# A change to a kernel

A Trainium2 kernel in raw Bass. Each change is traced through the code before it is run; then its result is given, and at the end why.

## The inputs

From the reference program:

~~~python
D_MODEL = 1024
BATCH = 1
SEQ = 512
DEPTH = 1
GRID_W = 64
CTX_LEN = 256
N_MIXERS = 4
D_FF = 4 * D_MODEL
N_MOD = 6
EPS = 1e-6
CONV_W = 3
HG_HEAD_DIM = 128
HG_HEADS = D_MODEL // HG_HEAD_DIM
HG_CHUNK = 32
S5_GROUP = 16
S5_GROUPS = D_MODEL // S5_GROUP
S5_STATE = 64
S5_DT_MIN = 1e-3
S5_DT_MAX = 1e-1
NA_HEADS = 16
NA_HEAD_DIM = D_MODEL // NA_HEADS
NA_ROWS = 8
NA_COLS = 16
NA_STRIP = 2 * NA_COLS
DEPTH_2 = 2
N_ATTN_HEADS = 8
HEAD_DIM = D_MODEL // 16
ATTN_DIM = N_ATTN_HEADS * HEAD_DIM
Q_BLOCK = 128
FORGET_BIAS_MEAN = 3.0
POOL_WINDOWS = (2, 4, 8, 16)
N_POOL_GROUPS = len(POOL_WINDOWS)
POOL_GROUP_DIM = D_MODEL // 8
POOL_DIM = N_POOL_GROUPS * POOL_GROUP_DIM
EVEN_IN_DIM = 3 * ATTN_DIM + N_ATTN_HEADS + POOL_DIM
EVEN_MIX_DIM = ATTN_DIM + POOL_DIM
CONV_DIM = D_MODEL
CONV_WIDTH = 31
D_FF_2 = 2816
FFN_CONV_WIDTH = 3
N_EVEN = (DEPTH_2 + 1) // 2
N_ODD = DEPTH_2 // 2
_drawn_inputs = setup_inputs
def setup_inputs(seed=0):
    out = dict(first_inputs(seed))
    for name, value in second_inputs(seed + 1).items():
        if name != "x":
            out[name + "_2"] = value
    return out
def setup_inputs(seed=0):
    import zlib
    import numpy as np
    out = dict(_drawn_inputs(seed))
    spreads = {}
    factors = {'norm_gains': 3.136,
     'even_q_norm_g_2': 6.268,
     'even_k_norm_g_2': 4.957,
     'odd_dw_b_2': 3.386,
     'odd_ln_b_2': 6.951,
     'ffn_conv_b_2': 3.341,
     'odd_norm_g_2': 3.405,
     'odd_ln_g_2': 3.218}
    for name, (base, spread) in spreads.items():
        noise = np.random.default_rng([zlib.crc32(name.encode()), seed]).standard_normal(out[name].shape)
        drawn = base * np.exp(spread * noise) if base else spread * noise
        out[name] = jnp.asarray(drawn.astype(out[name].dtype))
    for name, factor in factors.items():
        out[name] = (out[name] * factor).astype(out[name].dtype)
    return out
~~~

## The kernel

This version passes the check below. Parts that the changes do not touch are left out, as marked.

~~~python
from contextlib import ExitStack
import concourse.bass as bass
from concourse import mybir
F32 = mybir.dt.float32
F32R = mybir.dt.float32r
ALU = mybir.AluOpType
ACT = mybir.ActivationFunctionType
AX = mybir.AxisListType
ds = bass.ds
P = 128
T = 512
TB = T // P
D = 1024
DC = D // P
F1 = 4 * D
F2 = 2816
NG = F2 // P
HEADS, DH = 8, 64
WINDOWS = (2, 4, 8, 16)
WINDOW_STEPS = sum(w.bit_length() - 1 + w - 1 for w in WINDOWS)
TAPS = 31
PADU = TAPS - 1
TAPS_PE = (0, 2, 4, 4, 5, 6, 10, 10)
TAPS_ADD = (10, 11, 11, 10, 9, 8, 8, 8)
TAPS_EARLY = (10, 10, 10, 10, 10, 10, 9)
TAPS_AHEAD = 6
ADDS_AHEAD = (6, 8, 8, 7, 6, 5)
TAPS_DVE = tuple(TAPS - a - b for a, b in zip(TAPS_PE, TAPS_ADD))
RING = 6
POOL_SUMS = 4
EPS = 1e-6
UW = 256
MASKED = 1e30
LN_EXP, SILU, SIGMOID = "natural_log_exp_and_others", "silu_and_others", "sigmoid_and_others"
U_SCIN, U_SCOUT, U_MLP = 0, 12, 16
U_EVEN = U_MLP + 32
U_EOUT = U_EVEN + 8
U_PW1 = U_EOUT + 4 + 34
U_PW2 = U_PW1 + 8
U_FFN = (U_EOUT + 4, U_PW2 + 4)
U_END = U_FFN[1] + 34
GROUPS = ((0, 4, 8), (4, 4, 8), (8, 3, 6))
ROWS, TILE_ROWS = {}, []
for _names in ([("ada_b", 48), ("gains", 32), ("sc_conv", 24), ("c", 8)],
               [("even_norm", 8), ("odd_norm", 8), ("dw_b", 8), ("ln_g", 8), ("ln_b", 8),
# ... lines 46 to 57 left out
S_EPS, S_BF, S_CS, S_MOD, S_DUMP = 0, 1, 2, 10, 58
S_MN, S_RS, S_RR = 112, 120, 128
# ... lines 60 to 87 left out
def program(nc, i, out):
    ctx = ExitStack()
    with ctx:
# ... lines 91 to 99 left out
        HH = at("HH", 48, [P, 8, T], F32R)
# ... lines 101 to 112 left out
        XROW = at("XROW", 128, [P, TB, D])
        ARAW_2 = at("ARAW_2", 156.5, [P, 2, 8, UW])
        XSQ = [at("XSQ0", 188.5, [P, D]), at("XSQ1", 200.75, [P, D])]
# ... lines 116 to 119 left out
        MACC = at("MACC", 148.5, [P, 6 * D])
# ... lines 121 to 127 left out
        CV = at("CV", 148.5, [P, DC, T])
# ... lines 129 to 132 left out
        DG = at("DG", 172.5, [P, 2, max(TAPS_PE), P])
        PIVOT = at("PIVOT", 186.5, [P, T])
        C0H = at("C0H", 196.5, [P, T], F32R)
        CP = at("CP", 48, [P, 8, T])
# ... lines 137 to 144 left out
        TF = at("TF", 192.5, [P, 2, T])
# ... lines 146 to 148 left out
        R = at("R", 200.75, [P, T])
# ... lines 150 to 155 left out
        PS_ = ctx.enter_context(nc.psum_tensor("PSUM", [P, 8, T], F32))
# ... lines 157 to 159 left out
        TAP_BANKS, SUM_BANK, SQUARE_BANK = ((4, 5), (6, 7)), 4, 5
        def col(name, k=0, n=1):
            t, r = ROWS[name]
            return VCOL[:, ds(k + (TILE_COL[t] + r), n)] if not isinstance(k, int) else \
                VCOL[:, TILE_COL[t] + r + k:TILE_COL[t] + r + k + n]
# ... lines 165 to 214 left out
        n_q, n_s, n_p, n_b, n_1 = (sem("ln_" + x) for x in
                                   ("square", "sums_pe", "sums_pool", "squares_pool", "channel_sum"))
        n_d, n_v, n_l, n_r = (sem("ln_" + x) for x in ("mean_squared", "variance", "ln", "rsqrt"))
        n_c, n_t, n_a, n_h = (sem("ln_" + x) for x in ("centred", "scaled", "silu", "hi"))
# ... lines 219 to 222 left out
        def first_square(c):
            return MACC[:, 2 * D + c * T:2 * D + c * T + T]
# ... lines 225 to 238 left out
        def _(sp):
# ... lines 240 to 369 left out
            for b in range(TB):
                sp.wait_ge(s_ya, b + 1)
                sp.dma_start(out[0, b * P:b * P + P, 3 * UW:D], XROW[:, b, 3 * UW:D]).then_inc(s_out, 16)
            sp.wait_ge(s_out, 16 * (3 + TB))
        @block.gpsimd
        def _(pool):
# ... lines 376 to 434 left out
            def add_scaled(n):
                for k in range(1, TAPS_ADD[n]):
# ... lines 437 to 442 left out
                    pool.tensor_tensor(CP[:, n, :], CP[:, n, :], PRD[:, before % RING, :], ALU.add).then_inc(g_a, 1)
            def add_sums(n):
                pool.wait_ge(g_x, n + 1)
                pool.wait_ge(n_p, n - 1)
                pool.tensor_tensor(SQ[:, :], SQ[:, :], CV[:, n, :], ALU.add).then_inc(n_p, 1)
# ... lines 448 to 454 left out
            pool.tensor_tensor(CP[:, 0, :], CV[:, 0, :], PIVOT[:, :], ALU.add).then_inc(g_z, 1)
            pool.tensor_tensor(CV[:, 1, :], CV[:, 1, :], PIVOT[:, :], ALU.add).then_inc(g_z, 1)
            add_scaled(4)
            pool.wait_ge(g_z, 2)
            pool.tensor_tensor(SQ[:, :], CP[:, 0, :], CV[:, 1, :], ALU.add).then_inc(n_p, 1)
# ... lines 460 to 468 left out
        def _(act):
            def hi_half(u, j, half, kn=8):
# ... lines 471 to 476 left out
                act.activation(WH[:, j, a:b, :], RAW[:, j, a:b, :], ACT.Copy).then_inc(s_hi, 1)
# ... lines 478 to 480 left out
            def square(stat, m, src):
# ... lines 482 to 485 left out
                act.activation(TF[:, m % 2 if isinstance(m, int) else 0, :], src, ACT.Square).then_inc(s_sqr, 1)
            def m_at_least(m, n):
                return not isinstance(m, int) or m >= n
            def rms(stat, scale, bank=ST_BANK):
                act.wait_ge(s_ss, stat + 1)
                act.activation(R[:, :], PS_[:, bank, :], ACT.Ln, bias=sc_(S_EPS), scale=scale).then_inc(s_ln, 1)
                act.wait_ge(s_ln, stat + 1)
                act.activation(R[:, :], R[:, :], ACT.Exp, scale=-0.5).then_inc(s_r, 1)
            def split_shift(m, gs, sh, chunks=range(DC)):
                for c in chunks:
                    act.wait_ge(sp_t, 8 * m + c + 1)
                    act.activation(TF[:, c % 2, :], TA[:, c % 2, :], ACT.Identity, scale=sc_(gs + c),
                                   bias=sc_(sh + c)).then_inc(sp_y, 1)
                    act.wait_ge(sp_y, 8 * m + c + 1)
                    act.activation(XH[:, c, :], TF[:, c % 2, :], ACT.Copy).then_inc(sp_h, 1)
            def first_hi(i, units=range(FIRST)):
                for u in units:
# ... lines 503 to 507 left out
                    act.activation(hi, raw, ACT.Copy).then_inc(s_hi0, 1)
            def root_of_rows():
# ... lines 510 to 517 left out
                act.activation(sc_(S_RR, TB), sc_(S_RS, TB), ACT.Ln, bias=sc_(S_EPS), scale=1.0 / D).then_inc(s_ln, 1)
                act.wait_ge(s_ln, ST_X0 + 1)
                act.activation(sc_(S_RR, TB), sc_(S_RR, TB), ACT.Exp, scale=-0.5).then_inc(s_r, 1)
# ... lines 521 to 525 left out
            def split(m, gain, k):
                for c in range(DC):
                    act.wait_ge(sp_t, 8 * m + c + 1)
                    act.activation(XH[:, c, :], TA[:, c % 2, :], ACT.Copy, scale=col(gain, k + c)).then_inc(sp_h, 1)
            def split_unscaled(stat, c, gain, k):
                act.wait_ge(s_xu, 8 * stat + c + 1)
                act.activation(XH[:, c, :], X[:, c, :], ACT.Copy, scale=col(gain, k + c)).then_inc(sp_g, 1)
            act.wait_ge(s_ve, 1)
            act.activation(sc_(S_CS, 8), col("c", 0, 8), ACT.Silu).then_inc(s_cs, 1)
# ... lines 535 to 537 left out
            def high_first(c):
# ... lines 539 to 542 left out
                act.activation(TF[:, c % 2, :], TA[:, c % 2, :], ACT.Identity, scale=sc_(S_GS0 + c),
                               bias=sc_(S_MOD + c)).then_inc(sp_y, 1)
# ... lines 545 to 557 left out
            for u in range(12):
# ... lines 559 to 572 left out
                if u % 3 == 2:
                    for c in range(2):
                        n = 2 * step + c
                        act.wait_ge(c_g, n + 1)
                        act.activation(HH[:, n, :], TA[:, c, :], ACT.Copy).then_inc(c_h, 1)
            act.activation(PS_[:, S0_BANK, :], PS_[:, S0_BANK, :], ACT.Ln).then_inc(s_ms, 1)
            act.wait_ge(s_ms, 1)
            act.activation(PS_[:, S0_BANK, :], PS_[:, S0_BANK, :], ACT.Exp, scale=-2.0).then_inc(s_ms, 1)
            for u in range(12, 16):
# ... lines 582 to 588 left out
                for n in (2 * (u - 12), 2 * (u - 12) + 1):
                    if n >= 2:
                        act.wait_ge(x_sq, max(1, n - 2))
                    act.activation(gated_square(n), Y[:, n, :], ACT.Square, scale=sc_(S_MG0 + n)).then_inc(x_q, 1)
# ... lines 593 to 596 left out
            act.activation(SQ[:, :], TF[:, 0, :], ACT.Ln, scale=1.0 / D).then_inc(s_ln, 1)
            act.wait_ge(s_ln, ST_X1 + 1)
            act.activation(SQ[:, :], SQ[:, :], ACT.Exp, scale=-0.5).then_inc(s_r, 1)
            act.wait_ge(s_sm, 19)
            split_shift(1, S_GS1, S_MOD + 24)
            for g in range(4):
                with act.Fori(0, 2) as it:
                    for j in range(2):
                        u = it * 2 + (U_MLP + 8 * g + j)
                        hi_half(u + 2, j, 0)
                        for c in range(2):
                            act.wait_ge(m_r, it * 4 + (8 * g + 2 * j + c + 1))
                            act.activation(TF[:, c, :], TA[:, c, :], ACT.Square).then_inc(m_f, 1)
# ... lines 610 to 621 left out
            act.activation(FH[:, :, :], FRAW[:, :, :], ACT.Copy).then_inc(s_fh, 1)
# ... lines 623 to 634 left out
            rms(ST_X2, 1.0 / D)
# ... lines 636 to 638 left out
            act.activation(CA[:, 0, 0:T], CA[:, 0, 0:T], ACT.Exp, scale=-1.0).then_inc(e_a, 1)
            act.wait_ge(e_a, 2)
            act.activation(CA[:, 0, 0:T], CA[:, 0, 0:T], ACT.Ln, bias=ONES[0:8, 0:1]).then_inc(e_a, 1)
            def tile_squares(m):
# ... lines 643 to 645 left out
                for n in (m, m + 1):
# ... lines 647 to 649 left out
                    act.activation(SQH[:, n % 2, :], SQT[:, QK_TILES[n], :], ACT.Copy).then_inc(e_hi, 1)
            def tile_roots(m):
                for n in (m, m + 1):
                    act.wait_ge(s_hn, n + 1)
                    act.activation(SQT[:, QK_TILES[n], :], PS_[:, 6 + n % 2, :], ACT.Ln, bias=sc_(S_EPS), scale=1.0 / DH
                                   ).then_inc(e_ln, 1)
                for n in (m, m + 1):
                    act.wait_ge(e_ln, n + 1)
                    act.activation(SQT[:, QK_TILES[n], :], SQT[:, QK_TILES[n], :], ACT.Exp, scale=-0.5).then_inc(e_r, 1)
            act.activation(BDR[:, :], BD[:, :], ACT.Copy).then_inc(e_bd, 1)
# ... lines 660 to 666 left out
            def decay_rows(n):
                act.wait_ge(e_cr, 32)
                act.wait_ge(a_qk, 2 * n + 2)
                act.activation(QS[64:65, n % 2, :], CR[64:65, n, :], ACT.Copy).then_inc(a_row, 1)
                act.activation(KS[96:97, n % 2, :], CR[96:97, n, :], ACT.Copy).then_inc(a_row, 1)
            def turned_exponentials(k):
# ... lines 673 to 676 left out
                act.activation(PT[:, k % 2, 0:n], PS_[:, 4 + k % 2, 0:n], ACT.Copy).then_inc(a_tc, 1)
# ... lines 678 to 681 left out
            for b in (2, 3):
                act.activation(V[:, b, UW:2 * UW], PS_[:, 3, b % 2 * UW:b % 2 * UW + UW], ACT.Copy, scale=sc_(S_RT + b)
                               ).then_inc(s_vr, 1)
            for s in range(4 * HEADS + 2):
                if s >= 2:
                    turned_exponentials(s - 2)
                if s < 4 * HEADS:
                    n = (s % 4 + 1) * P
                    act.wait_ge(a_min, s + 1)
                    act.activation(PR[:, s % 2, 0:n], PS_[:, S_BANKS[s % 3], 0:n], ACT.Exp, scale=-1.0,
                                   bias=sc_(S_MN + s % 8), accum_out=sc_(S_RS + s % 8)).then_inc(a_e, 1)
# ... lines 693 to 696 left out
                if s % 4 == 3 and 11 <= s < 27:
# ... lines 698 to 700 left out
                    act.activation(HHP[:, POOL_TILES[g], :], PS_[:, POOL_BANK, :], ACT.Copy, scale=col("pool_scale", g)
                                   ).then_inc(e_ph, 1)
            for c in range(4):
                act.wait_ge(a_ot, 4 * c + 4)
                act.activation(HH[:, c, :], PS_[:, 4 + c, :], ACT.Copy).then_inc(a_h, 1)
            def out_window(stat, u, n, gain, k):
                first = u in (U_EOUT, U_PW2)
# ... lines 708 to 718 left out
            rms(ST_F0, 1.0 / D)
            def turned_copy(nth, n):
                b = nth % 2 * 2
                act.wait_ge(s_yt, nth + 1)
                act.activation(XROW[:, b:b + 2, n * UW:n * UW + UW],
                               PS_[:, TURN_BANKS[nth % 4], :].rearrange("p (b n) -> p b n", b=2), ACT.Copy
                               ).then_inc(s_yc, 1)
            def feed_forward(layer, next_stat):
# ... lines 727 to 729 left out
                for first, steps, kn in GROUPS:
                    with act.Fori(0, steps) as it:
                        for j, half in ((0, 0), (1, NG)):
                            hi_half(it * 2 + (u + 2 + j), j, 0)
                            for c in range(2):
# ... lines 735 to 738 left out
                                act.activation(TA[:, c, :], ZP[:, c, 2:T + 2], ACT.Identity,
                                               scale=col(f"fw{layer}2", it * 2 + (half + 2 * first + c)),
                                               bias=col(f"fb{layer}", it * 2 + (half + 2 * first + c))).then_inc(f_t, 1)
                            hi_half(it * 2 + (u + 2 + j), j, 1)
                            for c in range(2):
                                if j == 0:
                                    act.wait_ge(f_y, it * 8 + (2 * t0 + 8 * first + 3 + c))
                                    act.activation(TF[:, c, :], TA[:, c, :], ACT.Silu).then_inc(f_s, 1)
                                else:
                                    act.wait_ge(f_p, it * 2 + (t0 // 2 + 2 * first + c + 1))
                                    act.activation(HH[:, ds(it * 2 + c, 1), :], TF[:, c:c + 1, :], ACT.Copy).then_inc(f_h, 1)
# ... lines 750 to 772 left out
            rms(ST_X3, 1.0 / D)
# ... lines 774 to 776 left out
            def square_chunk(n):
                if n < 2:
                    act.wait_ge(g_z, n + 1)
                else:
                    act.wait_ge(g_x, n + 1)
                    if n <= POOL_SUMS + 2:
                        act.wait_ge(n_b, max(1, n - 2))
                    else:
                        act.wait_ge(n_s, n - POOL_SUMS - 2)
                act.activation(TA[:, n % 2, :], CV[:, n, :] if n else CP[:, 0, :], ACT.Square).then_inc(n_q, 1)
            def diagonals(n):
                if n >= 3:
                    act.wait_ge(g_m, n - 2)
                for k in range(TAPS_PE[n]):
                    act.activation(DG[:, n % 2, k, :], IDENT[:, :].bitcast(F32), ACT.Copy,
                                   scale=col("dw_w0", 8 * (TAPS - TAPS_PE[n] + k) + n)).then_inc(g_d, 1)
            for n in range(DC):
                j, single = n % 2, n == DC - 1
                if n == 2:
                    act.wait_ge(g_x, 1)
                    act.activation(C0H[:, :], CV[:, 0, :], ACT.Copy).then_inc(g_0, 1)
# ... lines 798 to 800 left out
                act.activation(TF[:, j, :], PS_[:, 2 * j + 1, :], ACT.Sigmoid).then_inc(g_s, 1)
# ... lines 802 to 808 left out
                if n == 2:
                    act.wait_ge(g_n, 1)
                    act.activation(PIVOT[:, :], PS_[:, TAP_BANKS[0][0], :], ACT.Copy).then_inc(g_c, 1)
                act.wait_ge(g_u, n + 1)
                for k in range(TAPS_ADD[n]):
# ... lines 814 to 816 left out
                    act.activation(PRD[:, before % RING, :] if k else CP[:, n, :], UPAD[:, n, tap:tap + T], ACT.Copy,
                                   scale=col("dw_w0", 8 * tap + n)).then_inc(g_p, 1)
# ... lines 819 to 825 left out
                elif n == 5:
                    square_chunk(2)
                    square_chunk(3)
                elif n == 6:
                    square_chunk(4)
            act.preload_act_table_set(LN_EXP)
            square_chunk(DC - 1)
            act.wait_ge(n_1, 1)
            act.activation(TF[:, 0, :], PS_[:, SUM_BANK, :], ACT.Square, scale=1.0 / D).then_inc(n_d, 1)
            act.wait_ge(n_v, 1)
            act.activation(R[:, :], R[:, :], ACT.Ln, bias=sc_(S_EPS)).then_inc(n_l, 1)
            act.wait_ge(n_l, 1)
            act.activation(R[:, :], R[:, :], ACT.Exp, scale=-0.5).then_inc(n_r, 1)
            act.preload_act_table_set(SILU)
            for c in range(DC):
                act.wait_ge(n_t, c + 1)
                if c >= 2:
                    act.wait_ge(s_x, 48 + c - 1)
                act.activation(TF[:, c % 2, :], CV[:, c, :] if c else CP[:, 0, :], ACT.Silu, scale=col("ln_g", c),
                               bias=col("ln_b", c)).then_inc(n_a, 1)
                act.wait_ge(n_a, c + 1)
                act.activation(HH[:, c, :], TF[:, c % 2, :], ACT.Copy).then_inc(n_h, 1)
            act.preload_act_table_set(LN_EXP)
            for u in range(U_PW2, U_PW2 + 4):
                out_window(ST_F1, u, 2 * (u - U_PW2), "ffn_norm", 8)
            rms(ST_F1, 1.0 / D)
            feed_forward(1, None)
            for n in range(3):
                for half in range(2):
                    turned_copy(2 * n + 2 + half, n)
        @block.vector
        def _(dve):
            tt, stt = dve.tensor_tensor, dve.scalar_tensor_tensor
            def lo_half(u, j, half, kn=8):
                dve.wait_ge(s_hi, halves(u, half + 1))
                a, b = (0, 4) if half == 0 else (4, kn)
                tt(WL[:, j, a:b, :], RAW[:, j, a:b, :], WH[:, j, a:b, :].bitcast(F32), ALU.subtract).then_inc(s_lo, 1)
            def prep_late(u):
                lo_half(u, 1, 0)
                lo_half(u, 1, 1)
            def clear_sum(stat):
                dve.memset(SQ[:, :], 0.0).then_inc(s_sqa, 1)
            def add_square(stat, m):
                dve.wait_ge(s_sqr, squares_before(stat) + m + 1)
                dve.wait_ge(s_sqa, sum_steps(stat) + 1 + m)
                tt(SQ[:, :], SQ[:, :], TF[:, m % 2, :], ALU.add).then_inc(s_sqa, 1)
            def banks(j, c):
                return PS_[:, 2 * j + c, :]
            def mod_unit(a, k0=0, k1=8):
# ... lines 875 to 883 left out
                for k in range(k0, k1):
# ... lines 885 to 889 left out
                    stt(dst, w, s, dst, ALU.mult, ALU.add).then_inc(s_as if k < 7 else s_ad, 1)
            def split(m, gs=None, gain=None, k=0):
                dve.wait_ge(s_r, (ST_X0, ST_X1, ST_X3)[m] + 1)
                def scaled(c):
                    tt(TA[:, c % 2, :], X[:, c, :], R[:, :], ALU.mult).then_inc(sp_t, 1)
                scaled(0)
                scaled(1)
                for c in range(DC):
                    dve.wait_ge(sp_h, 8 * m + c + 1)
                    if gain is None:
                        tt(XL[:, c, :], TF[:, c % 2, :], XH[:, c, :].bitcast(F32), ALU.subtract).then_inc(s_x, 1)
                    else:
                        stt(XL[:, c, :], TA[:, c % 2, :], col(gain, k + c), XH[:, c, :].bitcast(F32), ALU.mult,
                            ALU.subtract).then_inc(s_x, 1)
# ... lines 904 to 907 left out
            def lo_unscaled(stat, c, gain, k):
                dve.wait_ge(sp_g, 8 * ROOT_LATE.index(stat) + c + 1)
                stt(XL[:, c, :], X[:, c, :], col(gain, k + c), XH[:, c, :].bitcast(F32), ALU.mult, ALU.subtract
                    ).then_inc(s_x, 1)
            def post_norm(stat, nth, gate, gain):
                dve.wait_ge(s_r, stat + 1)
                def scaled(c):
                    tt(TA[:, c % 2, :], Y[:, c, :], R[:, :], ALU.mult).then_inc(s_pn, 1)
                scaled(0)
                dve.wait_ge(s_ac, 7)
                tt(sc_(S_MOD + 40, 8), PS_[:, COL_BANK, 40:48], col("ada_b", 40, 8), ALU.add).then_inc(s_sm, 1)
                dve.wait_ge(s_sm, 20)
                tt(sc_(S_MG1, 8), sc_(S_MOD + 40, 8), col("gains", 24, 8), ALU.mult).then_inc(s_sm, 1)
                dve.wait_ge(s_sm, 21)
                for c in range(DC):
                    dve.wait_ge(s_pn, 8 * nth + c + 1)
                    stt(X[:, c, :], TA[:, c % 2, :], sc_(gate + c), X[:, c, :], ALU.mult, ALU.add).then_inc(s_xu, 1)
# ... lines 925 to 933 left out
            def residual_window(u, j, n, stat=None, dst=X, first=False, prep=True, gain=None, k=0):
# ... lines 935 to 946 left out
                if gain is not None:
                    if n == 0:
                        lo_half(u + 2, j, 0)
                        lo_half(u + 2, j, 1)
# ... lines 951 to 954 left out
                if prep and not (stat is not None and n == 6 and gain is None):
                    lo_half(u + 2, j, 0)
                    lo_half(u + 2, j, 1)
# ... lines 958 to 967 left out
            def x_lo(c):
                dve.wait_ge(sp_h, c + 1)
                tt(XL[:, c, :], TF[:, c % 2, :], XH[:, c, :].bitcast(F32), ALU.subtract).then_inc(s_x, 1)
# ... lines 971 to 976 left out
            def first_lo(i, units=range(FIRST)):
                for u in units:
                    raw, hi, lo = first_unit(u, i)
                    dve.wait_ge(s_hi0, pieces(i, u))
                    tt(lo, raw, hi.bitcast(F32), ALU.subtract).then_inc(s_lo0, 1)
# ... lines 982 to 984 left out
            dve.tensor_scalar(sc_(S_B1, 8), col("ada_b", 8, 8), 1.0, None, ALU.add).then_inc(s_sm, 1)
# ... lines 986 to 989 left out
            def first_vectors(i):
                dve.wait_ge(s_ap, i + 1)
                dve.wait_ge(s_ac, i + 1)
                for n in (2 * i, 2 * i + 1):
                    dve.tensor_scalar(sc_(S_GS0 + n), PS_[:, COL_BANK, 8 + n:9 + n], sc_(S_B1 + n), col("gains", n),
                                      ALU.add, ALU.mult).then_inc(s_sm, 1)
                tt(sc_(S_MOD + 2 * i, 2), PS_[:, COL_BANK, 2 * i:2 * i + 2], col("ada_b", 2 * i, 2), ALU.add).then_inc(s_sm, 1)
            dve.wait_ge(s_ac, 1)
            for n in range(2):
                gs = dve.tensor_scalar(sc_(S_GS0 + n), PS_[:, COL_BANK, 8 + n:9 + n], sc_(S_B1 + n), col("gains", n),
# ... lines 1000 to 1005 left out
            tt(sc_(S_MOD), PS_[:, SHIFT_BANKS[0], 0:1], col("ada_b", 0), ALU.add).then_inc(s_sm, 1)
# ... lines 1007 to 1012 left out
            tt(sc_(S_MOD + 1), PS_[:, SHIFT_BANKS[1], 1:2], col("ada_b", 1), ALU.add).then_inc(s_sm, 1)
# ... lines 1014 to 1032 left out
            for u in range(12):
# ... lines 1034 to 1036 left out
                if u % 3 == 0:
                    dve.tensor_copy(TF[:, 0, :], banks(j, 0))
                    dve.tensor_copy(TF[:, 1, :], banks(j, 1)).then_inc(s_ev, 1)
                    if u == 0:
                        turned_vectors(1)
                        dve.wait_ge(s_ve, 2)
                        dve.tensor_scalar(sc_(S_Q8), col("q_g"), -DH ** -0.5, None, ALU.mult).then_inc(s_sm, 1)
                elif u % 3 == 1:
                    dve.wait_ge(s_ev, u)
                    for c in range(2):
                        tt(ZP[:, c, 1:T + 1], banks(j, c), TF[:, c, :], ALU.mult).then_inc(c_z, 1)
                    dve.wait_ge(c_z, 2 * step + 2)
                    dve.tensor_copy(sc_(S_DUMP), sc_(S_EPS)).then_inc(s_ev, 1)
                    for tap, off in ((0, 0), (2, 2)):
                        for c in range(2):
# ... lines 1052 to 1056 left out
                            stt(TA[:, c, :], ZP[:, c, off:off + T], col("sc_conv", 8 * tap + n), TA[:, c, :],
# ... lines 1058 to 1070 left out
                if u % 3 == 2:
                    for c in range(2):
                        n = 2 * step + c
                        dve.wait_ge(c_h, n + 1)
                        tt(HL[:, n, :], TA[:, c, :], HH[:, n, :].bitcast(F32), ALU.subtract).then_inc(s_h, 1)
# ... lines 1076 to 1079 left out
            tt(sc_(S_MOD + 16, 8), PS_[:, COL_BANK, 16:24], col("ada_b", 16, 8), ALU.add).then_inc(s_sm, 1)
            dve.wait_ge(s_sm, 15)
            tt(sc_(S_MG0, 8), sc_(S_MOD + 16, 8), col("gains", 8, 8), ALU.mult).then_inc(s_sm, 1)
            dve.wait_ge(s_sm, 16)
            dve.tensor_scalar(sc_(S_2MG0, 8), sc_(S_MG0, 8), 2.0, None, ALU.mult).then_inc(s_sm, 1)
            for u in range(12, 16):
# ... lines 1086 to 1092 left out
                for n in (n0, n0 + 1):
                    if n >= 2:
                        dve.wait_ge(x_sp, max(1, n - 2))
                    stt(cross_product(n), Y[:, n, :], sc_(S_2MG0 + n), X[:, n, :], ALU.mult, ALU.mult).then_inc(x_p, 1)
# ... lines 1097 to 1106 left out
            def gated(c):
                tt(Y[:, c, :], Y[:, c, :], R[:, :], ALU.mult).then_inc(s_pn, 1)
            def updated(c):
                dve.wait_ge(s_pn, c + 1)
                stt(X[:, c, :], Y[:, c, :], sc_(S_MG0 + c), X[:, c, :], ALU.mult, ALU.add).then_inc(s_xu, 1)
# ... lines 1112 to 1117 left out
            tt(v, PS_[:, S2_BANK, :], R[:, :], ALU.mult).then_inc(x_v, 1)
# ... lines 1119 to 1122 left out
            tt(v, v, R[:, :], ALU.mult).then_inc(x_v, 1)
            dve.wait_ge(x_v, 3)
            dve.wait_ge(s_ms, 2)
            stt(v, PS_[:, S0_BANK, :], float(D), v, ALU.mult, ALU.add).then_inc(s_ss, 1)
# ... lines 1127 to 1131 left out
            tt(sc_(S_MOD + 24, 16), PS_[:, COL_BANK, 24:40], col("ada_b", 24, 16), ALU.add).then_inc(s_sm, 1)
            dve.wait_ge(s_sm, 18)
            stt(sc_(S_GS1, 8), sc_(S_MOD + 32, 8), 1.0, col("gains", 16, 8), ALU.add, ALU.mult).then_inc(s_sm, 1)
            updated(1)
            scaled(1)
            for c in range(DC):
                dve.wait_ge(sp_h, 8 + c + 1)
                tt(XL[:, c, :], TF[:, c % 2, :], XH[:, c, :].bitcast(F32), ALU.subtract).then_inc(s_x, 1)
# ... lines 1140 to 1172 left out
            tt(FL[:, :, :], FRAW[:, :, :], FH[:, :, :].bitcast(F32), ALU.subtract).then_inc(s_fl, 1)
# ... lines 1174 to 1181 left out
            tt(CA[:, 1, 0:T], PS_[0:8, COL_BANK, :], R[0:8, :], ALU.mult).then_inc(e_g, 1)
            dve.wait_ge(e_g, 1)
            dve.tensor_scalar(CA[:, 1, 0:T], CA[:, 1, 0:T], small[0:8, S_BF:S_BF + 1], None, ALU.add).then_inc(e_f, 1)
            def log_decays():
                dve.wait_ge(e_a, 3)
                stt(TF[0:8, 1, :], CA[:, 1, 0:T], 0.0, CA[:, 0, 0:T], ALU.min, ALU.subtract).then_inc(e_c, 1)
                dve.wait_ge(e_c, 1)
                dve.memset(CA[:, :, 0:256], 0.0)
                dve.tensor_copy(CA[:, 0, 256:256 + T], TF[0:8, 1, :]).then_inc(e_c, 1)
# ... lines 1191 to 1196 left out
            def scaled_head(n):
# ... lines 1198 to 1201 left out
                stt(QS[0:DH, n % 2, :], QK[lo:hi, pair, :], small[lo:hi, S_Q8:S_Q8 + 1], SQT[lo:hi, pair, :],
                    ALU.mult, ALU.mult).then_inc(a_qk, 1)
                stt(KS[0:DH, n % 2, :], QK[lo:hi, pair + 4, :], col("k_g")[lo:hi, :], SQT[lo:hi, pair + 4, :],
                    ALU.mult, ALU.mult).then_inc(a_qk, 1)
            for p in range(8):
                u, j = U_EVEN + p, p % 2
                dve.wait_ge(s_mm, u + 1)
                if p < 2:
                    dve.wait_ge(s_zero, 1)
                    for c in range(2):
                        tt(UP[:, 2 * p + c, 16:], banks(j, c), R[:, :], ALU.mult).then_inc(e_u, 1)
# ... lines 1213 to 1216 left out
                elif p < 6:
                    m = 2 * (p - 2)
                    for c in range(2):
                        tt(QK[:, QK_TILES[m + c], :], banks(j, c), R[:, :], ALU.mult).then_inc(e_q, 1)
# ... lines 1221 to 1230 left out
                if p < 7:
                    lo_half(u + 2, j, 0)
                    lo_half(u + 2, j, 1)
                if 2 <= p < 6:
                    for n in (2 * p - 4, 2 * p - 3):
                        dve.wait_ge(e_hi, n + 1)
                        tt(SQL[:, n % 2, :], SQT[:, QK_TILES[n], :], SQH[:, n % 2, :].bitcast(F32), ALU.subtract
# ... lines 1238 to 1250 left out
                if p == 6:
                    dve.wait_ge(e_w, WINDOW_STEPS)
                    for g, w in enumerate(WINDOWS):
                        stt(UP[:, g, 16:], POOLED[g][:, :], 1.0 / w, UP[:, g, 16:], ALU.mult, ALU.subtract
# ... lines 1255 to 1257 left out
            for s in range(4 * HEADS + 4):
# ... lines 1259 to 1273 left out
                if s == 6 or s == 10:
                    lo_half(U_EOUT + 1, 1, s // 10)
                if s % 4 == 0 and 12 <= s < 28:
                    g = s // 4 - 3
                    dve.wait_ge(e_ph, g + 1)
                    stt(HLP[:, POOL_TILES[g], :], PS_[:, POOL_BANK, :], col("pool_scale", g),
                        HHP[:, POOL_TILES[g], :].bitcast(F32), ALU.mult, ALU.subtract).then_inc(s_x, 1)
            for c in range(4):
                dve.wait_ge(a_h, c + 1)
                tt(HL[:, c, :], PS_[:, 4 + c, :], HH[:, c, :].bitcast(F32), ALU.subtract).then_inc(s_x, 1)
# ... lines 1284 to 1286 left out
            def feed_forward(layer, next_stat):
# ... lines 1288 to 1291 left out
                for first, steps, kn in GROUPS:
                    with dve.Fori(0, steps) as it:
                        for j, half in ((0, 0), (1, NG)):
# ... lines 1295 to 1298 left out
                            for c in range(2):
                                tt(ZP[:, c, 2:T + 2], banks(j, c), R[:, :], ALU.mult).then_inc(f_z, 1)
                            lo_half(it * 2 + (u + 2 + j), j, 0)
                            dve.wait_ge(f_z, z + 2)
                            dve.tensor_copy(sc_(S_DUMP), sc_(S_EPS)).then_inc(s_ev, 1)
                            for tap in (1, 0):
                                for c in range(2):
# ... lines 1306 to 1310 left out
                                    stt(TA[:, c, :], ZP[:, c, tap:tap + T],
                                        col(f"fw{layer}{tap}", it * 2 + (half + 2 * first + c)), TA[:, c, :],
                                        ALU.mult, ALU.add).then_inc(f_y, 1)
                            if j == 1:
                                for c in range(2):
                                    dve.wait_ge(f_y, y + 3 + c)
                                    dve.wait_ge(f_s, it * 2 + (t0 // 2 + 2 * first + c + 1))
                                    tt(TF[:, c, :], TF[:, c, :], TA[:, c, :], ALU.mult).then_inc(f_p, 1)
                            lo_half(it * 2 + (u + 2 + j), j, 1)
                            if j == 1:
                                for c in range(2):
                                    n = it * 2 + c
                                    dve.wait_ge(f_h, it * 2 + (t0 // 2 + 2 * first + c + 1))
                                    tt(HL[:, ds(n, 1), :], TF[:, c:c + 1, :], HH[:, ds(n, 1), :].bitcast(F32),
                                       ALU.subtract).then_inc(s_h, 1)
# ... lines 1326 to 1340 left out
            def pw1_window(n):
# ... lines 1342 to 1344 left out
                tt(UPAD[:, n, PADU:], PS_[:, 2 * j, :], TF[:, j, :], ALU.mult).then_inc(g_u, 1)
                dve.wait_ge(g_u, n + 1)
                dve.tensor_copy(sc_(S_DUMP), sc_(S_EPS)).then_inc(s_ev, 1)
                if n < DC - 1:
                    lo_half(U_PW1 + n + 2, j, 0)
                    lo_half(U_PW1 + n + 2, j, 1)
            def taps(n):
                done, single = sum(TAPS_DVE[:n]), n == DC - 1
                a, b = (PS_[:, bank, :] for bank in TAP_BANKS[n % 2])
                for tap in range(TAPS_DVE[n]):
                    if n + 1 < DC and tap == TAPS_EARLY[n]:
                        pw1_window(n + 1)
                    src, w = UPAD[:, n, tap:tap + T], col("dw_w0", 8 * tap + n)
                    if tap == 0:
                        dve.tensor_scalar(b, src, w, col("dw_b", n), ALU.mult, ALU.add).then_inc(g_v, 1)
# ... lines 1360 to 1368 left out
                        dve.wait_ge(g_v, done + (tap - 1))
                    acc = a if tap % 2 and not single else b
                    stt(acc, src, w, acc, ALU.mult, ALU.add).then_inc(g_v, 1)
                dve.wait_ge(g_v, done + TAPS_DVE[n])
                dve.wait_ge(g_a, added_tap(n, TAPS_ADD[n]))
                tt(CP[:, n, :], b, CP[:, n, :], ALU.add).then_inc(g_o, 1)
                dve.wait_ge(g_o, n + 1)
                if single:
                    dve.wait_ge(g_m, n)
                tt(CV[:, n, :], a, CP[:, n, :], ALU.add).then_inc(g_x, 1)
            dve.wait_ge(s_zero, 5)
            pw1_window(0)
            for n in range(DC):
                taps(n)
            lo_half(U_PW2 + 1, 1, 0)
            lo_half(U_PW2 + 1, 1, 1)
            dve.wait_ge(n_s, DC - POOL_SUMS - 1)
            dve.wait_ge(n_d, 1)
            stt(R[:, :], PS_[:, SQUARE_BANK, :], 1.0 / D, TF[:, 0, :], ALU.mult, ALU.subtract).then_inc(n_v, 1)
            def chunk(c):
                return CV[:, c, :] if c else CP[:, 0, :]
            def centred(c):
                stt(chunk(c), PS_[:, SUM_BANK, :], -1.0 / D, chunk(c), ALU.mult, ALU.add).then_inc(n_c, 1)
            def normed(c):
                dve.wait_ge(n_c, c + 1)
                tt(chunk(c), chunk(c), R[:, :], ALU.mult).then_inc(n_t, 1)
            centred(0)
            centred(1)
            centred(2)
            dve.wait_ge(n_r, 1)
            normed(0)
            normed(1)
            for c in range(DC):
                if c + 3 < DC:
                    centred(c + 3)
                dve.wait_ge(n_h, c + 1)
                tt(HL[:, c, :], TF[:, c % 2, :], HH[:, c, :].bitcast(F32), ALU.subtract).then_inc(s_x, 1)
                if c + 2 < DC:
                    normed(c + 2)
            clear_sum(ST_F1)
            for u in range(U_PW2, U_PW2 + 4):
                residual_window(u, u % 2, 2 * (u - U_PW2), ST_F1, gain="ffn_norm", k=8)
            feed_forward(1, None)
            dve.wait_ge(s_yc, 2)
            for b in range(TB):
                dve.wait_ge(s_yr, b + 1)
                tt(XROW[:, b, 3 * UW:D], PS_[:, LAST_BANKS[b], 0:UW], XROW[:, b, 3 * UW:D], ALU.add).then_inc(s_ya, 1)
        @block.tensor
        def _(pe):
            def product(u, j, mh, ml, kn=8, ready=None, base_=0, stat=None):
                pe.wait_ge(s_ev, u - 1)
                for k in range(kn):
                    if k == 0 or k == 4:
                        pe.wait_ge(s_lo, halves(u, k // 4 + 1))
# ... lines 1423 to 1465 left out
            def h_units(u0, n, base_, kn=8):
                with pe.Fori(0, n // 2) as it:
                    for j in range(2):
                        product(it * 2 + (u0 + j), j, HH, HL, kn, s_h, base_)
            def keep_busy(n, bank=7):
                for _ in range(n):
                    pe.matmul(PS_[:, bank, :], IDENT[:, :].bitcast(F32), VCOL[:, 0:T], start=True, stop=True)
# ... lines 1473 to 1481 left out
            def two_squares(stat, bank):
                for m in (6, 7):
                    pe.wait_ge(s_sqr, squares_before(stat) + m + 1)
                    mm = pe.matmul(PS_[:, bank, :], ONES[:, :], TF[:, m % 2, :], start=False, stop=(m == 7))
# ... lines 1486 to 1512 left out
            def first_root():
                pe.wait_ge(s_dg, TB)
                for b in range(TB):
                    mm = pe.matmul(PS_[:, ST_BANK, b * P:b * P + P], ONES[:, :], TF[:, 1, b * P:b * P + P],
# ... lines 1517 to 1779 left out
            def out_chunk(u, n):
# ... lines 1781 to 1783 left out
                else:
                    k, xh, xl = n - 4, HH[:, n - 4, :], HL[:, n - 4, :]
# ... lines 1786 to 1813 left out
            def first_two(u, base_, kn):
                for k0, k1, j in ((0, 4, 0), (0, 4, 1), (4, kn, 0), (4, kn, 1)):
# ... lines 1816 to 1818 left out
                    for k in range(k0, k1):
                        pe.wait_ge(s_h, base_ + k + 1)
                        for c in range(2):
                            wh, wl = (w[:, j, k, c * P:c * P + P] for w in (WH, WL))
                            o = PS_[:, 2 * j + c, :]
                            pe.matmul(o, wh, HH[:, k, :], start=(k == 0), stop=False)
                            pe.matmul(o, wh, HL[:, k, :], start=False, stop=False)
                            mm = pe.matmul(o, wl, HH[:, k, :], start=False, stop=(k == kn - 1))
                    if k1 == kn:
                        mm.then_inc(s_mm, 1)
            def feed_forward(layer):
                u, h = U_FFN[layer], 40 + 22 * layer
                for first, steps, kn in GROUPS:
# ... lines 1832 to 1840 left out
                    elif layer == 0:
                        first_two(u, h + 2 * first, kn)
                        product(u + 2, 0, HH, HL, kn, s_h, h + 2 * first)
                        product(u + 3, 1, HH, HL, kn, s_h, h + 2 * first)
# ... lines 1845 to 1855 left out
            def last_columns(u, base_, kn):
# ... lines 1857 to 1861 left out
                product(u + 2, u % 2, HH, HL, kn, s_h, base_)
# ... lines 1863 to 1867 left out
                for b in range(TB):
# ... lines 1869 to 1875 left out
                    for k in range(kn):
                        xh, xl = (x[:, k, b * P:b * P + P] for x in (HH, HL))
# ... lines 1878 to 1885 left out
            keep_busy(3)
            def chunk_sums(n):
                pe.wait_ge(g_x, n + 1)
                mm = pe.matmul(PS_[:, SUM_BANK, :], ONES[:, :], CV[:, n, :], start=False, stop=(n == DC - 1))
                if n == DC - 1:
                    mm.then_inc(n_1, 1)
                pe.wait_ge(n_q, n + 1)
                pe.matmul(PS_[:, SQUARE_BANK, :], ONES[:, :], TA[:, n % 2, :], start=False, stop=(n == DC - 1)
                          ).then_inc(n_s, 1)
            def first_sums():
                pe.wait_ge(g_x, DC - 1)
                pe.wait_ge(n_p, POOL_SUMS)
                pe.matmul(PS_[:, SUM_BANK, :], ONES[:, :], SQ[:, :], start=True, stop=False)
                pe.wait_ge(n_b, POOL_SUMS)
                pe.matmul(PS_[:, SQUARE_BANK, :], ONES[:, :], SQS[:, :], start=True, stop=False)
                for n in range(POOL_SUMS + 1, DC - 1):
                    chunk_sums(n)
            def taps(n):
                first = sum(TAPS_PE[:n])
                o = PS_[:, TAP_BANKS[n % 2][0], :]
# ... lines 1906 to 1909 left out
                for k in range(TAPS_PE[n]):
# ... lines 1911 to 1913 left out
                    tap = TAPS - TAPS_PE[n] + k
                    mm = pe.matmul(o, DG[:, n % 2, k, :], UPAD[:, n, tap:tap + T], start=(k == 0),
                                   stop=(n == 1 and k == TAPS_PE[n] - 1))
# ... lines 1917 to 1919 left out
            def unit_with_taps(n):
# ... lines 1921 to 1924 left out
                for k in range(1 if n == 0 else 0, 8):
                    if k == 0 or k == 4:
                        pe.wait_ge(s_lo, halves(u, k // 4 + 1))
                    if k == 2 and n == 3:
                        pe.wait_ge(g_0, 1)
                        pe.matmul(PS_[:, TAP_BANKS[0][0], :], MASK[:, :], C0H[:, :], start=True, stop=True).then_inc(g_n, 1)
                    if k == 4 and n >= 2:
                        taps(n - 1)
                    pe.wait_ge(s_x, 40 + k + 1)
                    for c in range(2):
                        wh, wl = (w[:, j, k, c * P:c * P + P] for w in (WH, WL))
                        o = PS_[:, 2 * j + c, :]
                        pe.matmul(o, wh, XH[:, k, :], start=(k == 0), stop=False)
                        pe.matmul(o, wh, XL[:, k, :], start=False, stop=False)
                        mm = pe.matmul(o, wl, XH[:, k, :], start=False, stop=(k == 7))
                mm.then_inc(s_mm, 1)
            pe.wait_ge(g_k, 1)
            for n in range(DC):
                unit_with_taps(n)
            taps(DC - 1)
            chunk_sums(DC - 1)
            keep_busy(5, TAP_BANKS[1][1])
            two_units(U_PW2, HH, HL, 48, n_h, 1)
            for j in range(2):
                product(U_PW2 + 2 + j, j, HH, HL, 8, s_x, 48)
            feed_forward(1)
_INS = ["x", "c", "ada_w", "ada_b", "norm_gains", "mlp_w_in", "mlp_w_out", "sc_w_in", "sc_conv", "sc_w_out",
        "even_norm_g_2", "even_w_in_2", "even_b_f_2", "even_q_norm_g_2", "even_k_norm_g_2", "even_w_pool_2",
        "even_pool_scale_2", "even_w_out_2", "odd_norm_g_2", "odd_w_pw1_2", "odd_dw_w_2", "odd_dw_b_2",
        "odd_ln_g_2", "odd_ln_b_2", "odd_w_pw2_2", "ffn_norm_g_2", "ffn_w_up_2", "ffn_conv_w_2",
        "ffn_conv_b_2", "ffn_w_down_2"]
def kernel(**inputs):
    import numpy as _np
    import concourse.bacc as _bacc
    from concourse.bass_utils import run_bass_kernel_spmd as _run
    nc = _bacc.Bacc("TRN2", target_bir_lowering=False, num_devices=1)
    arrays, args = {}, {}
# ... lines 1962 to 1965 left out
    out = nc.dram_tensor("out", (1, T, D), F32, kind="ExternalOutput").ap()
# ... lines 1967 to 1969 left out
~~~

## The check

Each version is built for the chip and then run in the instruction-level simulator with its race detector on. The run must end, and the outputs must be finite and agree with the reference within bounds. A version can fail by a data race, a semaphore race, a deadlock, NaN or inf, wrong values, a read of memory that it has not written, or a refusal by the build. The simulator fills memory that was never written with NaN and refuses most reads of bytes that still belong to an earlier tile.

## Change 1, to the kernel above

~~~diff
--- before.py
+++ after.py
@@ -838,13 +838,16 @@
             act.activation(R[:, :], R[:, :], ACT.Exp, scale=-0.5).then_inc(n_r, 1)
             act.preload_act_table_set(SILU)
             for c in range(DC):
+                z = CV[:, c, :] if c else CP[:, 0, :]
                 act.wait_ge(n_t, c + 1)
+                if c == 0:
+                    act.activation(HH[:, c, :], z, ACT.Silu, scale=col("ln_g", c), bias=col("ln_b", c)).then_inc(n_h, 1)
                 if c >= 2:
                     act.wait_ge(s_x, 48 + c - 1)
-                act.activation(TF[:, c % 2, :], CV[:, c, :] if c else CP[:, 0, :], ACT.Silu, scale=col("ln_g", c),
-                               bias=col("ln_b", c)).then_inc(n_a, 1)
-                act.wait_ge(n_a, c + 1)
-                act.activation(HH[:, c, :], TF[:, c % 2, :], ACT.Copy).then_inc(n_h, 1)
+                act.activation(TF[:, c % 2, :], z, ACT.Silu, scale=col("ln_g", c), bias=col("ln_b", c)).then_inc(n_a, 1)
+                if c:
+                    act.wait_ge(n_a, c + 1)
+                    act.activation(HH[:, c, :], TF[:, c % 2, :], ACT.Copy).then_inc(n_h, 1)
             act.preload_act_table_set(LN_EXP)
             for u in range(U_PW2, U_PW2 + 4):
                 out_window(ST_F1, u, 2 * (u - U_PW2), "ffn_norm", 8)
@@ -1381,10 +1384,6 @@
             for n in range(DC):
                 taps(n)
             lo_half(U_PW2 + 1, 1, 0)
-            lo_half(U_PW2 + 1, 1, 1)
-            dve.wait_ge(n_s, DC - POOL_SUMS - 1)
-            dve.wait_ge(n_d, 1)
-            stt(R[:, :], PS_[:, SQUARE_BANK, :], 1.0 / D, TF[:, 0, :], ALU.mult, ALU.subtract).then_inc(n_v, 1)
             def chunk(c):
                 return CV[:, c, :] if c else CP[:, 0, :]
             def centred(c):
@@ -1392,19 +1391,26 @@
             def normed(c):
                 dve.wait_ge(n_c, c + 1)
                 tt(chunk(c), chunk(c), R[:, :], ALU.mult).then_inc(n_t, 1)
+            dve.wait_ge(n_1, 1)
             centred(0)
+            dve.wait_ge(n_s, DC - POOL_SUMS - 1)
+            dve.wait_ge(n_d, 1)
+            stt(R[:, :], PS_[:, SQUARE_BANK, :], 1.0 / D, TF[:, 0, :], ALU.mult, ALU.subtract).then_inc(n_v, 1)
             centred(1)
             centred(2)
             dve.wait_ge(n_r, 1)
             normed(0)
             normed(1)
             for c in range(DC):
-                if c + 3 < DC:
-                    centred(c + 3)
                 dve.wait_ge(n_h, c + 1)
+                dve.wait_ge(n_a, c + 1)
                 tt(HL[:, c, :], TF[:, c % 2, :], HH[:, c, :].bitcast(F32), ALU.subtract).then_inc(s_x, 1)
                 if c + 2 < DC:
                     normed(c + 2)
+                if c + 3 < DC:
+                    centred(c + 3)
+                if c == 1:
+                    lo_half(U_PW2 + 1, 1, 1)
             clear_sum(ST_F1)
             for u in range(U_PW2, U_PW2 + 4):
                 residual_window(u, u % 2, 2 * (u - U_PW2), ST_F1, gain="ffn_norm", k=8)
@@ -1943,7 +1949,7 @@
                 unit_with_taps(n)
             taps(DC - 1)
             chunk_sums(DC - 1)
-            keep_busy(5, TAP_BANKS[1][1])
+            keep_busy(4, TAP_BANKS[1][1])
             two_units(U_PW2, HH, HL, 48, n_h, 1)
             for j in range(2):
                 product(U_PW2 + 2 + j, j, HH, HL, 8, s_x, 48)
~~~

### Trace

1. The hunks, in order.
   - ACT SiLU loop: `z` names `CV[:, c, :] if c else CP[:, 0, :]`. For c = 0 a SiLU of `z` goes straight to `HH[:, 0, :]` (n_h), then a SiLU of `z` goes to `TF[:, 0, :]` (n_a). For c ≥ 1 the old pair of instructions stays.
   - DVE: `lo_half(U_PW2 + 1, 1, 1)`, the n_s and n_d waits and the `stt` into R leave their place.
   - DVE: `wait_ge(n_1, 1)` and `centred(0)` now precede the n_s and n_d waits and the R `stt`. Inside the loop an n_a wait is added, `centred(c + 3)` moves after `normed(c + 2)`, and the half `lo_half` comes at c = 1.
   - PE: `keep_busy` drops from 5 to 4 matmuls on bank 7.

2. ACT loop, counts. c = 0: n_t ≥ 1, HH write gives n_h = 1, TF write gives n_a = 1. c = 1: n_t ≥ 2, TF[1] gives n_a = 2, a wait for n_a ≥ 2, the copy gives n_h = 2. c = 7: n_t ≥ 8, s_x ≥ 54, n_a = 8, n_h = 8. Each semaphore still ends at 8. Each is incremented by ACT alone, in index order, so the counts are sound.

3. ACT loop, consumers. DVE's `HL[:, c, :] = TF[:, c % 2, :] - HH[:, c, :]` now needs both n_h ≥ c + 1 and n_a ≥ c + 1. For c = 0 n_h no longer implies that TF[0] is written, and the added `dve.wait_ge(n_a, c + 1)` covers that. For c = 2, TF[0] is rewritten after s_x ≥ 49, which is the HL[0] subtraction. TF reuse is held.

4. ACT loop, the bytes. Does any operand of the new instruction share memory with another? The declarations are `HH = at("HH", 48, [P, 8, T], F32R)` and `CP = at("CP", 48, [P, 8, T])`. Both start at 48 KiB and both have rows of 512 × 4 = 2048 bytes, so HH[:, n, :] and CP[:, n, :] are the same bytes for every n. HH[:, 0, :] and CP[:, 0, :] are both 48 to 50 KiB.

5. For c = 0, `z` is CP[:, 0, :]. The first instruction reads z and writes HH[:, 0, :], in place over z. The second, `act.activation(TF[:, c % 2, :], z, ACT.Silu, ...)`, reads z again. In the old order TF was computed from CP first, n_a was awaited, and only then was HH[:, 0, :] overwritten. The new order destroys the source before its second read.

6. Is there anything between the two that orders them? After the HH write come `.then_inc(n_h, 1)`, then `if c >= 2` (not taken for c = 0), then the TF activation. No ACT wait on n_h stands between them. The code elsewhere waits for its own results on this engine, as with `act.wait_ge(n_l, 1)` before the Exp that reads R. On the ScalarE queue the instructions start in order. Issue order is not completion, however, and the Trainium skill's VectorE page records a ScalarE accumulator output read stale by the next operation when no semaphore stood between. So the TF read of 48 to 50 KiB and the HH write of the same bytes form a read after write that nothing orders.

7. If the two did run one after the other, what values follow? HH[0] = round(silu(g·z + b)). TF[0] = silu(g·HH[0] + b), a second application. HL[0] = TF[0] − HH[0], so HH + HL gives the doubly activated chunk 0. That is finite and wrong in one of eight input chunks of the pw2 product. The aliasing therefore harms both the ordering and the values. For c ≥ 1, z is CV at 148.5 KiB, outside HH, so only chunk 0 is affected.

8. DVE, `centred(0)` moved up. It reads `PS_[:, SUM_BANK, :]` (bank 4) after n_1 ≥ 1. ACT after the same `act.wait_ge(n_1, 1)` runs `act.activation(TF[:, 0, :], PS_[:, SUM_BANK, :], ACT.Square, ...)`. Is there an order between the two? Formerly DVE waited for n_d, which that Square increments, before `centred(0)`. Now both engines are released by the same increment and read bank 4 on all partitions together.

9. The Trainium skill's PSUM page says that two engines on one bank and quadrant at once raise a collision, with ScalarE read against VectorE read included, and that the colliding reads mostly return wrong data. So this is a second unordered pair, a bank conflict. Whether the checker reports two reads is not shown by the printed lines. The finding of step 6 does not depend on it.

10. `centred(0)` writes CP[:, 0, :]. Are the earlier readers of CP[0] done at n_1? Pool's `SQ = CP[0] + CV[1]` increments n_p, and PE's `first_sums` waited for n_p ≥ 4. ACT's square of chunk 0 feeds the n_b sums (Pool lines left out), and PE waited for n_b ≥ 4. PE then issued the last sum matmul, which increments n_1. Those readers are finished.

11. DVE, the R `stt`. It reads SQUARE_BANK (5) after n_s ≥ 8 − 4 − 1 = 3, that is chunks 5, 6 and 7, and TF[0] after n_d. Both waits moved with it. ACT's Ln of R waits for n_v, so that chain is intact.

12. DVE loop order. Before the loop n_c = 3. c = 0: `normed(2)` needs n_c ≥ 3, then `centred(3)` gives 4. c = 1: `normed(3)` needs 4, then `centred(4)`. c = 4: `normed(6)` needs 7, supplied by `centred(6)` at c = 3. c = 5: `normed(7)` needs 8, supplied at c = 4. No wait lacks its increment.

13. The moved `lo_half(U_PW2 + 1, 1, 1)` waits for s_hi. Formerly DVE passed that wait before n_v, on which ACT's Ln depends, so ACT's conversion lies earlier in ACT's stream. PE needs the s_lo increment only later, and the DVE loop up to c = 1 waits only on ACT. ACT at c = 2 needs s_x ≥ 49, already given at c = 0. No cycle appears.

14. `keep_busy(4, TAP_BANKS[1][1])` writes bank 7, last read by DVE before g_x = 8, which PE waited for in `chunk_sums(7)`. One matmul fewer changes only time.

15. Weighing. The certain fault is at c = 0 of the ACT loop: HH[0] lies on CP[0], and the TF SiLU reads those bytes with no wait after the write. A race detector meets it as an unordered write and read; the bank 4 reads of step 8 are a second candidate of the same kind and come earlier in time. Wrong values in chunk 0 would be the outcome if the two ran one after the other and the simulator did not refuse the read. The forecast is a data race, with wrong values as the second possibility.

Verdict before the run: it fails with a data race (chance of passing: 3 in 100).

### Result

The version failed with a data race.

~~~text
PsumBankConflict: PSUM bank conflict (core 0): Activation READ(PSUM) and the earlier DVE READ(PSUM) both use PSUM bank 4, partitions 0-31, and nothing orders them: the earlier instruction is DVE instruction #1315 and engine Activation is only synchronized with DVE instructions through #1313.
Prior Instruction I-6968 : DVE TensorScalarPtr wait:S[ln_channel_sum]>=1 out=[dt.float32@CP_90_set:[[4096, 128], [1, 512]]] in=[dt.float32@PSUM_set+2048:[[4096, 128], [1, 512]], -0.0009765625, dt.float32@CP_90_set:[[4096, 128], [1, 512]]] op0=AluOpType.mult reverse0=False op1=AluOpType.add reverse1=False apply_transpose=False is_tensor_scalar_addr=False is_scalar_tensor_tensor=True is_tensor_tensor_scan=False negate_second_output=False  update:S[ln_centred]++1
Current Instruction I-3336 : ACT Activation wait:S[ln_channel_sum]>=1 out=[dt.float32@TF_99_set:[[1024, 128], [1, 512]]] in=[dt.float32@PSUM_set+2048:[[4096, 128], [1, 512]], 0, 0.0009765625, 0] func=ActivationFunctionType.Square  update:S[ln_mean_squared]++1
~~~

## Trying a fix

Step 8 found it: DVE #1315 is `centred(0)`, Activation I-3336 the Square, both released by n_1 on bank 4; Activation knows DVE only through #1313. Waiting for n_d orders them. Steps 4 to 7's HH[0] overwrite needs separate bytes: normalised chunk 0 goes to CV[0].

~~~diff
--- before.py
+++ after.py
@@ -839,5 +839,5 @@
             act.preload_act_table_set(SILU)
             for c in range(DC):
-                z = CV[:, c, :] if c else CP[:, 0, :]
+                z = CV[:, c, :]
                 act.wait_ge(n_t, c + 1)
                 if c == 0:
@@ -1391,6 +1391,6 @@
             def normed(c):
                 dve.wait_ge(n_c, c + 1)
-                tt(chunk(c), chunk(c), R[:, :], ALU.mult).then_inc(n_t, 1)
-            dve.wait_ge(n_1, 1)
+                tt(CV[:, c, :], chunk(c), R[:, :], ALU.mult).then_inc(n_t, 1)
+            dve.wait_ge(n_d, 1)
             centred(0)
             dve.wait_ge(n_s, DC - POOL_SUMS - 1)
~~~

The n_d wait puts the Square before `centred(0)` and needs nothing that DVE issues after it, so no cycle arises. Both SiLUs of chunk 0 now read CV[0] at 148.5 KiB, and HH[0] may overwrite CP[0] after n_t. Printed readers of CV[0], the C0H copy and Pool's pivot addition, precede n_1. All counts stay. The remaining risk is a left-out tensor reusing CV[0]; a pass is likely. Chance of passing: 86 in 100.

The patched version passed the check.

The run confirms that the patched version passes, though it was not run on a chip. The n_d wait cures the bank 4 pair; it gives up only the overlap of `centred(0)` with the Square, and makes the later n_d wait redundant. The direct SiLU into HH[0] stays first. No run tested the move to CV[0] alone. Its need is read from the code: `HH` and `CP` share their bytes, so the second SiLU of chunk 0 would read what the first one overwrites.

## Why change 1 failed

The rule that decides the case is on the Trainium skill's PSUM page: two engines on one bank and quadrant need an order, reads against reads included. Before the change `dve.wait_ge(n_d, 1)` stood ahead of `centred(0)` and supplied it.

A chip can be harmed too if the two reads overlap: with streams made to overlap, the page measured ScalarE read with VectorE read raising the collision on 20 of 20 executes, with mostly wrong data.

The trace in hindsight. The outcome was reached, but steps 6 and 15 rest it on a different pair; the reported cause is in steps 8 and 9. Step 8 decided it: "Now both engines are released by the same increment". Step 15 misranks: "the bank 4 reads of step 8 are a second candidate"; the bank 4 pair is what the run reported, and step 15 itself places it earlier in time. Steps 11 and 12 hold: the n_s threshold of 3 and the n_c counts recount correctly. The result settles step 9's doubt: the checker does report two reads. The HH and CP overlap of steps 4 to 7 can be read from the declarations, but its effect stays untested, since the patched version removes it together with the bank 4 pair. Steps 10 and 13 partly lean on left-out lines.

To carry over. When a PSUM read is moved ahead of a wait, list what else that wait ordered: if two engines released by the same increment both touch that bank and quadrant, something else must order their accesses, even if both only read.
